# A change to a kernel

A Trainium2 kernel in raw Bass. Each change is traced through the code before it is run; then its result is given, and at the end why.

## The inputs

From the reference program:

~~~python
D_MODEL = 1024
BATCH = 1
SEQ = 128
DEPTH = 1
DEC_BATCH = 1
DEC_SEQ = 128
PAST_LEN = 128
GRID_W = 64
HGRN_HEADS = 4
HGRN_HEAD_DIM = 128
HGRN_WIDTH = HGRN_HEADS * HGRN_HEAD_DIM
HGRN_CHUNK = 64
FOURIER_GROUPS = 4
FOURIER_GROUP_DIM = 64
FOURIER_WIDTH = FOURIER_GROUPS * FOURIER_GROUP_DIM
CONV_GROUPS = 4
CONV_WIDTH = 256
CONV_K = 3
N_BRANCHES = 3
IN_SPLITS = (HGRN_WIDTH, HGRN_WIDTH, HGRN_WIDTH, HGRN_WIDTH, HGRN_WIDTH, FOURIER_WIDTH, CONV_WIDTH, CONV_WIDTH, CONV_WIDTH, N_BRANCHES * D_MODEL)
IN_COLS = sum(IN_SPLITS)
N_EXPERTS = 64
TOP_K = 8
D_EXPERT = 256
D_SHARED = 256
ROUTED_SCALE = 2.5
ALPHA = (2 * DEPTH) ** 0.25
BETA = (8 * DEPTH) ** -0.25
LN_EPS = 1e-6
RMS_EPS = 1e-6
F_MIN = 1e-30
kernel_name = 'hybrid_hgrn2_fnet_conv_moe_diffusion_step'
F32 = jnp.float32
_drawn_inputs = setup_inputs
def setup_inputs(seed: int = 0) -> dict:
    key = jax.random.key(seed)
    ks = iter(jax.random.split(key, 32))
    def nrm(shape, scale):
        return scale * jax.random.normal(next(ks), shape, F32)
    D = D_MODEL
    return {
        'x_prompt': nrm((BATCH, SEQ, D), 1.0),
        'x_sample': nrm((DEC_BATCH, DEC_SEQ, D), 1.0),
        'c': nrm((DEC_BATCH, D), 1.0),
        'state_hgrn': nrm((DEC_BATCH, DEPTH, 2, HGRN_HEADS, HGRN_HEAD_DIM, HGRN_HEAD_DIM), 0.5),
        'c_ctx': nrm((D,), 1.0),
        'w_ada': nrm((DEPTH, D, 6 * D), D ** -0.5),
        'b_ada': nrm((DEPTH, 6 * D), 0.02),
        'w_in': nrm((DEPTH, D, IN_COLS), D ** -0.5),
        'b_gate': nrm((DEPTH, N_BRANCHES * D), 0.02),
        'hgrn_lb': nrm((DEPTH, 2, HGRN_WIDTH), 1.0),
        'hgrn_norm': 1.0 + nrm((DEPTH, HGRN_WIDTH), 0.02),
        'conv_w': nrm((DEPTH, CONV_K, CONV_WIDTH), CONV_K ** -0.5),
        'w_proj_hgrn': nrm((DEPTH, HGRN_WIDTH, D), HGRN_WIDTH ** -0.5),
        'w_proj_fourier': nrm((DEPTH, FOURIER_WIDTH, D), FOURIER_WIDTH ** -0.5),
        'w_proj_conv': nrm((DEPTH, CONV_WIDTH, D), CONV_WIDTH ** -0.5),
        'w_out': nrm((DEPTH, D, D), BETA * D ** -0.5),
        'ln1_g': 1.0 + nrm((DEPTH, D), 0.02),
        'ln1_b': nrm((DEPTH, D), 0.02),
        'ln2_g': 1.0 + nrm((DEPTH, D), 0.02),
        'ln2_b': nrm((DEPTH, D), 0.02),
        'w_router': nrm((DEPTH, D, N_EXPERTS), D ** -0.5),
        'b_router': nrm((DEPTH, N_EXPERTS), 0.01),
        'w_exp_gate': nrm((DEPTH, N_EXPERTS, D, D_EXPERT), D ** -0.5),
        'w_exp_up': nrm((DEPTH, N_EXPERTS, D, D_EXPERT), D ** -0.5),
        'w_exp_down': nrm((DEPTH, N_EXPERTS, D_EXPERT, D), BETA * D_EXPERT ** -0.5),
        'w_sh_gate': nrm((DEPTH, D, D_SHARED), D ** -0.5),
        'w_sh_up': nrm((DEPTH, D, D_SHARED), D ** -0.5),
        'w_sh_down': nrm((DEPTH, D_SHARED, D), BETA * D_SHARED ** -0.5),
    }
def setup_inputs(seed=0):
    import zlib
    import numpy as np
    out = dict(_drawn_inputs(seed))
    spreads = {}
    factors = {'state_hgrn': 8.0, 'b_gate': 3.844, 'hgrn_norm': 2.837, 'ln2_g': 2.9, 'ln2_b': 2.841}
    for name, (base, spread) in spreads.items():
        noise = np.random.default_rng([zlib.crc32(name.encode()), seed]).standard_normal(out[name].shape)
        drawn = base * np.exp(spread * noise) if base else spread * noise
        out[name] = __import__('jax').numpy.asarray(drawn.astype(out[name].dtype))
    for name, factor in factors.items():
        out[name] = (out[name] * factor).astype(out[name].dtype)
    return out
~~~

## The kernel

This version passes the check below. Parts that the changes do not touch are left out, as marked.

~~~python
from contextlib import ExitStack
import numpy as np
import concourse.bass as bass
from concourse import mybir
from concourse.alu_op_type import AluOpType as ALU
F32 = mybir.dt.float32
F32R = mybir.dt.float32r
I32 = mybir.dt.int32
U8 = mybir.dt.uint8
ACT = mybir.ActivationFunctionType
AXX = mybir.AxisListType.X
P = 128
D = 1024
KD = D // P
G = 2
TOK = G * P
# ... lines 17 to 29 left out
BANK = 512
# ... lines 31 to 34 left out
SETS = 2
JOBS = 4
QUAD = JOBS * SLOTS
PIECE = 2 * D
UP_HOMES, DOWN_HOMES = 6, 6
FIXED = 4
FIXED_SETS = 2
# ... lines 42 to 44 left out
SET_LOADS = [len(groups) for groups in SET_GROUPS]
N_SETS = len(SET_LOADS)
TURNS = N_SETS // SETS
N_LOADS = sum(SET_LOADS)
FIRST_LOAD = [sum(SET_LOADS[:s]) for s in range(N_SETS + 1)]
def ranked(at_least, at_most=JOBS):
    return sum(at_least <= n <= at_most for groups in SET_GROUPS[FIXED_SETS:] for n in groups)
def set_ranks():
    ranks = [[N_EXP - 1 - e for e in range(FIRST_LOAD[s], FIRST_LOAD[s + 1])] for s in range(FIXED_SETS)]
    at = {n: ranked(n + 1) for n in range(1, JOBS + 1)}
    for groups in SET_GROUPS[FIXED_SETS:]:
        ranks.append([])
        for n in groups:
            ranks[-1].append(at[n])
# ... lines 59 to 62 left out
JOB_ATS = [i * SLOTS for groups in SET_GROUPS for n in groups for i in range(n)]
N_JOBS = len(JOB_RANKS)
ROOM_STEPS = [(ranked(n + 1), SLOTS) for n in range(JOBS - 1, 0, -1)] + [(ranked(1), SLOTS), (N_EXP - FIXED, -2 * SLOTS)]
HALF = 2 * SLOTS
LATE_ITEMS = 64
# ... lines 68 to 75 stand in the diff
def shape_constants():
    parts = []
    def put(name, a):
        at = sum(x.shape[1] for x in parts)
        CST_COLS[name] = (at, at + a.shape[1])
        full = np.zeros((P, a.shape[1]), np.float32)
        full[:a.shape[0]] = a
        parts.append(full)
# ... lines 84 to 86 left out
    put("before", (i[:, None] < i[None, :]))
# ... lines 88 to 124 left out
CH_BYTES = KD * BANK
# ... lines 126 to 130 left out
K_HALVES = [range(0, KD // 2), range(KD // 2, KD)]
# ... lines 132 to 135 left out
CHUNKS = ([("ada", c) for c in ADA_EARLY] + MIDDLE
          + [("proj_fc", 0), ("proj_hgrn", 0), ("out", 0), ("out", 1)] + [("ada", c) for c in ADA_LAST]
          + [("shared_up", 0)])
CHUNK_NO = {c: n for n, c in enumerate(CHUNKS)}
CHUNK_DMAS = {"ada": 1, "in": 1, "proj_hgrn": 1, "proj_fc": 2, "out": 1, "shared_up": 2}
# ... lines 141 to 146 left out
PRODUCTS = ([("ada", ADA_EARLY[-1])]
# ... lines 148 to 151 left out
            + [("shared", f) for f in range(2)])
# ... lines 153 to 175 left out
SCRATCH = ([("step", s) for s in range(len(STEPS))]
# ... lines 177 to 181 left out
           + [("logits",), ("count",), ("place",), ("items",), ("rows",), ("item_rows",), ("late_before",), ("late_items",)])
# ... lines 183 to 186 left out
def schedule(steps_first):
# ... lines 188 to 201 left out
    for name in stages:
        yield "stage", name
def hybrid_layer(nc, x_prompt, x_sample, c, state_hgrn, c_ctx, w_ada, b_ada, w_in, b_gate, hgrn_lb, hgrn_norm,
                 conv_w, w_proj_hgrn, w_proj_fourier, w_proj_conv, w_out, ln1_g, ln1_b, ln2_g, ln2_b, w_router,
                 b_router, w_exp_gate, w_exp_up, w_exp_down, w_sh_gate, w_sh_up, w_sh_down,
                 table, masks, pos, y_prompt, y_sample, state_new):
    ctx = ExitStack()
    with ctx:
        def sem(name):
            return ctx.enter_context(nc.semaphore(name))
# ... lines 212 to 219 left out
        down_homes = keep("down_homes", [P, DOWN_HOMES - 1, PIECE])
# ... lines 221 to 242 left out
        ident, ones, before = con("ident"), con("ones"), con("before")
# ... lines 244 to 250 left out
        mod_row = mix("mod_row", [G, 2, BANK])
        b_ada_sb = mix("b_ada_sb", [G, 2, BANK])
        mod_a = up_homes[:, 4, 0:PIECE].rearrange("p (g d) -> p g d", g=G)
        mod_b = up_homes[:, 4, PIECE:2 * PIECE].rearrange("p (g d) -> p g d", g=G)
        h_t = down_homes[:, 4, :].rearrange("p (k t) -> p k t", k=KD)
        gates = down_homes[:, 1:4, :].rearrange("p s n -> p (s n)").rearrange("p (g b d) -> p g b d", g=G, b=NB)
        fgate, kgate = [up_homes[:, 3, n * PIECE:(n + 1) * PIECE].rearrange("p (d h t) -> p d h t", d=2, h=HEADS) for n in range(2)]
        decay = down_homes[:, 0, :].rearrange("p (d h t) -> p d h t", d=2, h=HEADS)
# ... lines 259 to 274 left out
        b_gate_sb = mix("b_gate_sb", [P, BANK])
# ... lines 276 to 302 left out
        y_hi = moe("y_hi", [P, 2, BANK], F32R)
        y_lo = moe("y_lo", [P, 2, BANK], F32R)
        put_back = moe("put_back", [P, SETS, G, P], F32R)
# ... lines 306 to 309 left out
        hid_sh = moe("hid_sh", [P, 2, TOK])
        silu_g = moe("silu_g", [P, DE])
        x_g = moe("x_g", [P, KD, SETS * QUAD])
        down_extra = moe("down_extra", [P, PIECE])
        up_extra = moe("up_extra", [P, 2 * PIECE])
        pick = moe("pick", [P, G, SETS * JOBS, SLOTS], F32R)
        h_hi = moe("h_hi", [P, G, KD, P], F32R)
# ... lines 317 to 328 stand in the diff
        score, biased, left_over, chosen, weight = [
            routing[:, (KD + 1 + G * n) * N_EXP:(KD + 1 + G * (n + 1)) * N_EXP].rearrange("p (g e) -> p g e", g=G) for n in range(5)]
        top8 = moe("top8", [P, G, TOP_K])
        total_w = moe("total_w", [P, G])
# ... lines 333 to 354 left out
        bank = [ctx.enter_context(nc.psum_tensor(f"bank{n}", [P, BANK], F32)) for n in range(8)]
        product_bank, scratch_bank, o_bank = bank[0:3], bank[3:5], bank[5:7]
        acc_bank = [bank[5], bank[6], bank[7], bank[0]]
# ... lines 358 to 386 left out
        gate_ready = sem("gate_ready")
        o_ready, square_ready, ms_ready, rms_ready = sem("o_ready"), sem("square_ready"), sem("ms_ready"), sem("rms_ready")
        a_ready = sem("a_ready")
        merged_ready = sem("merged_ready")
# ... lines 391 to 397 stand in the diff
            return bank_free[n % N_ROT], n // N_ROT + 1
        def read_out(use):
            n = SCRATCH_NO[use]
            return scratch_free[n % 2], n // 2 + 1
        def rotating(product):
            own = {("ada", ADA_LAST[1]): bank[6], ("shared", 0): bank[7], ("shared", 1): bank[0]}
# ... lines 404 to 416 left out
        mixer_done = sem("mixer_done")
# ... lines 418 to 424 left out
        down_in = [sem(f"down_in{n}") for n in range(DOWN_HOMES)]
# ... lines 426 to 440 left out
        y_done, y_hi_ready, y_lo_ready, scattered = sem("y_done"), sem("y_hi_ready"), sem("y_lo_ready"), sem("scattered")
# ... lines 442 to 444 left out
        def tok(g):
            return slice(g * P, (g + 1) * P)
        def rows8(w):
            return w.rearrange("(p k) n -> p k n", k=KD)
        def tiles(w):
            return w.rearrange("(k p) n -> p k n", p=P)
# ... lines 451 to 457 left out
        def _(sp):
            def weights(n, chunk):
# ... lines 460 to 463 left out
                cols = slice(c * BANK, (c + 1) * BANK)
                if kind == "ada":
                    sp.dma_start(by_k, rows8(w_ada[0])[:, :, cols]).then_inc(s, 16)
                elif kind == "in":
                    sp.dma_start(by_k, tiles(w_in[0])[:, :, cols]).then_inc(s, 16)
                elif kind == "proj_hgrn":
                    sp.dma_start(slot.rearrange("p (k n) -> p k n", k=HEADS), tiles(w_proj_hgrn[0])).then_inc(s, 16)
                elif kind == "proj_fc":
                    half = slot.rearrange("p (b k n) -> p b k n", b=2, k=2)
                    sp.dma_start(half[:, 0], tiles(w_proj_fourier[0])).then_inc(s, 16)
                    sp.dma_start(half[:, 1], tiles(w_proj_conv[0])).then_inc(s, 16)
                elif kind == "out":
                    sp.dma_start(by_k, tiles(w_out[0])[:, :, cols]).then_inc(s, 16)
# ... lines 477 to 480 left out
            def load_up(load, e, arrives=None, parts=(0, 1)):
                at = up_home(load)
# ... lines 483 to 485 left out
            def expert_of(load):
                if load < FIXED:
                    return N_EXP - FIXED + load
                return sp.value_load(load_expert[0:1, load:load + 1], min_val=0, max_val=N_EXP - 1)
            sp.dma_start(cond_t[:, 0, :], c_ctx.rearrange("(p k) -> p k", k=KD)).then_inc(cond_in, 16)
            sp.dma_start(cond_t[:, 1, :], c[0].rearrange("(p k) -> p k", k=KD)).then_inc(cond_in, 16)
            def first_weights(half):
                n, ks = CHUNK_NO[("in", FIRST)], K_HALVES[half]
                by_k = ring[:, ring_slot(n), :].rearrange("p (k n) -> p k n", k=KD)[:, ks.start:ks.stop]
                sp.dma_start(by_k, tiles(w_in[0])[:, ks.start:ks.stop, FIRST * BANK:(FIRST + 1) * BANK]).then_inc(first_in[half], 16)
# ... lines 496 to 499 left out
            for n, chunk in enumerate(CHUNKS):
# ... lines 501 to 505 left out
                if chunk == ("shared_up", 0):
                    sp.wait_ge(mixer_done, 4)
# ... lines 508 to 525 left out
            def load_down(load, e, arrives=None):
                at = down_home(load)
                sp.dma_start(down_home_at[at], w_exp_down[0, bass.ds(e, 1)].rearrange("a (p f) n -> p (a f n)", f=2)).then_inc(arrives or down_in[at], 16)
            def ups(loads):
                for load in loads:
                    at = up_home(load)
                    if load >= UP_HOMES:
                        sp.wait_ge(up_done, set_of(load - UP_HOMES) + 1)
                    elif at < RING:
                        sp.wait_ge(chunk_used, max(n for n in range(len(CHUNKS)) if ring_slot(n) == at) + 1)
                    elif at == RING + 1:
                        sp.wait_ge(norm_ready, 2 * G)
                    load_up(load, expert_of(load))
            def loads_of(s):
                return range(FIRST_LOAD[s], FIRST_LOAD[s + 1])
# ... lines 541 to 550 stand in the diff
                        sp.wait_ge(norm_ready, 2 * G)
# ... lines 552 to 560 stand in the diff
            sp.wait_ge(table_ready, 1)
            first = FIRST_LOAD[FIXED_SETS]
            ups([first, first + 2, first + 3, first + 1])
# ... lines 564 to 569 stand in the diff
            with sp.Fori(0, more) as t:
                e = [sp.value_load(late_expert[0:1, bass.ds(t * 2 + i, 1)], min_val=0, max_val=N_EXP - 1) for i in range(2)]
                sp.wait_ge(late_up_free, val(Count(t, 1, 1)))
                for i in range(2):
                    load_up(N_LOADS + i, e[i], late_up_in[i])
# ... lines 575 to 586 left out
            for h in range(2):
                cols = slice(h * BANK, (h + 1) * BANK)
# ... lines 589 to 593 left out
        def _(pool):
            def next_bias(n):
                if n + 1 < len(ADA_ROWS):
                    if n >= 1:
                        pool.wait_ge(*evacuated(("ada", ADA_ROWS[n - 1])))
                    load_bias(n + 1)
            def store_row(n):
                pool.wait_ge(*evacuated(("ada", ADA_ROWS[n])))
                nc.gpsimd.dma_start(mod_dram[:, n * BANK:(n + 1) * BANK], mod_row[:, n % 2, :]).then_inc(mod_stored[n % 2], 16)
            def load_bias(n):
                c = ADA_ROWS[n]
                nc.gpsimd.dma_start(b_ada_sb[:, n % 2, :], b_ada[:, c * BANK:(c + 1) * BANK].rearrange("a n -> (a n)").partition_broadcast(G)).then_inc(b_ada_in[n % 2], 16)
# ... lines 606 to 612 left out
            for what, at in schedule(True):
                if what == "stage":
                    continue
                if what == "step":
                    g, n = STEPS[at]
                    if n is not None:
# ... lines 619 to 621 left out
                        for d in range(2):
                            own = lambda t: t.rearrange("p h (m a i) -> p h m a i", a=2, i=LEVELS[n])[:, :, :, d, :]
                            nc.gpsimd.tensor_tensor(own(lev_k[:, at % 2]), own(kgate[:, d, :, tok(g)]), own(lev_e[:, at % 2]),
                                                    ALU.mult).then_inc(k_ready, 1)
                elif at[0] == "ada":
# ... lines 627 to 633 left out
                elif at[1] >= 7 and at[2] == 0:
                    if at[1] > 7:
                        pool.wait_ge(*evacuated(("in", at[1] - 1, 1)))
                    c = at[1] - 7
                    nc.gpsimd.dma_start(b_gate_sb[:, :], row(b_gate[0, c * BANK:(c + 1) * BANK])).then_inc(b_gate_in, 16)
            pool.wait_ge(merged_ready, 2 * G)
            spread(2, scale2)
            nc.gpsimd.drain().then_inc(mixer_done, 1)
# ... lines 642 to 645 left out
        def _(act):
# ... lines 647 to 664 left out
            for half in range(2):
                for n in (2 * half, 2 * half + 1):
# ... lines 667 to 673 left out
                    nc.scalar.activation(mod_part[:, n % 2], rotating(("ada", ADA_EARLY[-1]))[:, :], ACT.Copy).then_inc(
                        evacuated(("ada", c))[0] if n == len(ADA_EARLY) - 1 else early_out, 1)
                act.wait_ge(mod_ready, 2 * half + 2)
                act.wait_ge(x_turned, half + 1)
                for k in K_HALVES[half]:
                    nc.scalar.activation(h_t[:, k, tok(0)], x_turned_bank(0, half)[:, k % (KD // 2) * P:(k % (KD // 2) + 1) * P], ACT.Identity,
# ... lines 680 to 709 left out
            def stage(name):
                if name == "scan output":
# ... lines 712 to 714 left out
                    for d in range(2):
                        nc.scalar.activation(lev_e[:, d], fgate[:, d, :, tok(1)], ACT.Exp).then_inc(start_exp_ready, 1)
# ... lines 717 to 734 left out
                elif name == "fourier":
                    for d in range(2):
                        from_scratch(("state", d), state_out[:, d])
                    for d in range(2):
                        act.wait_ge(*read_out(("state", d)))
# ... lines 740 to 760 left out
            act.wait_ge(*evacuated(("in", 12, 1)))
# ... lines 762 to 770 left out
            act.drain().then_inc(mixer_done, 1)
            act.wait_ge(mixer_done, 4)
# ... lines 773 to 791 left out
            def silu_shared(f):
                act.wait_ge(product_ready, PRODUCT_NO[("shared", f)] + 1)
                if f:
                    act.wait_ge(*evacuated(("shared", f - 1)))
                nc.scalar.activation(silu_sh[:, :], rotating(("shared", f))[:, 0:TOK], ACT.Silu).then_inc(silu_sh_ready, 1)
# ... lines 797 to 803 left out
            def y_high(s):
                for h in range(2):
                    act.wait_ge(y_done, val(2 * s + h + 1))
                    need(scattered, s)
                    nc.scalar.activation(y_hi[:, h, :], y_bank[h][:, :], ACT.Copy).then_inc(y_hi_ready, 1)
# ... lines 809 to 826 left out
            def late_pass(t):
# ... lines 828 to 833 left out
                for h in range(2):
                    act.wait_ge(late_y_done, val(Count(t, 2, h + 1)))
                    nc.scalar.activation(y_hi[:, h, :], y_bank[h][:, :], ACT.Copy).then_inc(late_y_hi_ready, 1)
# ... lines 837 to 869 left out
        def _(dve):
# ... lines 871 to 926 left out
            def modulation_row(n):
# ... lines 928 to 939 left out
                ins.then_inc(evacuated(("ada", c))[0], 1)
# ... lines 941 to 948 left out
            def forget(d):
                for h in range(2):
                    dve.wait_ge(*evacuated(("in", 2 + d, h)))
# ... lines 952 to 989 left out
            def take_scores(s):
# ... lines 991 to 994 left out
                if s:
                    dve.wait_ge(*read_out(("step", s - 1)))
                nc.vector.copy_predicated(scores[:, g], mask_sb[:, m:m + 1, :].broadcast_to([P, HEADS, P]),
                                          scratch(("step", s))[:, :].rearrange("p (h t) -> p h t", h=HEADS)).then_inc(scratch_free[use % 2], 1)
            def scan_step(s):
# ... lines 1000 to 1004 left out
                if n is None:
                    nc.vector.tensor_tensor(lev_k[:, s % 2], kgate[:, 0, :, tok(g)], kgate[:, 1, :, tok(g)], ALU.add).then_inc(key_sum_ready, 1)
                else:
                    dve.wait_ge(query_exp_ready, s + 1)
                    nc.vector.tensor_tensor(lev_q[:, s % 2], q_t[:, :, tok(g)], lev_eq[:, s % 2], ALU.mult).then_inc(q_ready, 1)
            def convolution():
                for p in [("in", 5, 1), ("in", 6, 0), ("in", 6, 1)]:
                    dve.wait_ge(*evacuated(p))
# ... lines 1013 to 1025 left out
            def stage(name):
                if name == "scan output":
                    for s in range(len(STEPS) - 2, len(STEPS)):
                        take_scores(s)
                    for d in range(2):
                        dve.wait_ge(start_exp_ready, d + 1)
                        nc.vector.tensor_tensor(lev_q[:, d], q_t[:, :, tok(1)], lev_e[:, d], ALU.mult).then_inc(start_q_ready, 1)
# ... lines 1033 to 1037 left out
                    for d in range(2):
                        dve.wait_ge(end_exp_ready, d + 1)
                        nc.vector.tensor_tensor(kd_sb[:, d], kgate[:, d, :, tok(0)], lev_e[:, d], ALU.mult).then_inc(end_key_ready, 1)
# ... lines 1041 to 1053 left out
            for what, at in schedule(True):
                if what == "stage":
                    stage(at)
                elif what == "step":
                    if at == 0:
                        for h in range(2):
                            dve.wait_ge(*evacuated(("in", 0, h)))
# ... lines 1061 to 1065 left out
                elif at[1] >= 7:
# ... lines 1067 to 1075 left out
                    nc.vector.tensor_tensor(gates[:, g, b, h * BANK:(h + 1) * BANK], rotating(at)[:, :], b_gate_sb[:, :],
                                            ALU.add).then_inc(evacuated(at)[0], 1)
# ... lines 1078 to 1096 left out
            nc.vector.drain().then_inc(mixer_done, 1)
# ... lines 1098 to 1132 left out
            dve.wait_ge(mixer_done, 4)
            def hidden_shared(f):
                at = ("shared", f)
                dve.wait_ge(silu_sh_ready, f + 1)
                nc.vector.tensor_tensor(hid_sh[:, f, :], silu_sh[:, :], rotating(at)[:, TOK:2 * TOK], ALU.mult).then_inc(evacuated(at)[0], 1)
            dve.wait_ge(router_in, 32)
            dve.wait_ge(*read_out(("logits",)))
# ... lines 1140 to 1171 left out
            nc.vector.drain().then_inc(table_ready, 1)
# ... lines 1173 to 1211 left out
            def hidden(s, st):
                dve.wait_ge(silu_ready, val(s + 1))
                need(turned, s)
                nc.vector.scalar_tensor_tensor(hid[:, :], silu_g[:, :], slot_gate[:, st:st + 1], gu_bank[:, DE:2 * DE], ALU.mult, ALU.mult).then_inc(hid_ready, 1)
            def places(s, st, scatters):
                need(scattered, scatters)
                nc.vector.tensor_scalar(put_back[:, st].rearrange("p g t -> p (g t)"), con("tok_row"), slot_tok[:, st:st + 1], None, ALU.is_equal).then_inc(put_back_ready, 1)
            def y_low(s):
                for h in range(2):
                    dve.wait_ge(y_hi_ready, val(2 * s + h + 1))
                    nc.vector.tensor_tensor(y_lo[:, h, :], y_bank[h][:, :], y_hi[:, h, :].bitcast(F32), ALU.subtract).then_inc(y_lo_ready, 1)
            def late_pass(t):
# ... lines 1224 to 1230 left out
                nc.vector.tensor_scalar(put_back[:, 0].rearrange("p g t -> p (g t)"), con("tok_row"), slot_tok[:, 0:1], None, ALU.is_equal).then_inc(late_put_back_ready, 1)
# ... lines 1232 to 1235 left out
                for h in range(2):
                    dve.wait_ge(late_y_hi_ready, val(Count(t, 2, h + 1)))
                    nc.vector.tensor_tensor(y_lo[:, h, :], y_bank[h][:, :], y_hi[:, h, :].bitcast(F32), ALU.subtract).then_inc(late_y_lo_ready, 1)
# ... lines 1239 to 1256 left out
            b = awaited(("late_items",))
# ... lines 1258 to 1261 left out
            taken(("late_items",), nc.vector.tensor_copy(late_weight[:, :, :], two[:, 1]))
            nc.vector.drain().then_inc(table_ready, 1)
# ... lines 1264 to 1307 left out
        def _(pe):
            mm = nc.tensor.matmul
# ... lines 1310 to 1312 left out
            def bank_for(product):
                n = PRODUCT_NO[product]
                if n >= N_ROT:
                    pe.wait_ge(bank_free[n % N_ROT], n // N_ROT)
                return rotating(product)
# ... lines 1318 to 1322 left out
            def arrived(chunk):
                slot, full = chunk_arrived(chunk)
                pe.wait_ge(ring_in[slot], full)
                return ring[:, slot, :]
            def early_modulation(n):
# ... lines 1328 to 1336 left out
                nc.tensor.drain().then_inc(chunk_used, 1)
            def first_product(half, h):
# ... lines 1339 to 1350 left out
                if half and h:
                    nc.tensor.drain().then_inc(chunk_used, 1)
            def modulation(c):
# ... lines 1354 to 1360 left out
                nc.tensor.drain().then_inc(chunk_used, 1)
# ... lines 1362 to 1366 left out
            def w_in_product(at):
# ... lines 1368 to 1384 left out
                if h == 1:
                    nc.tensor.drain().then_inc(chunk_used, 1)
# ... lines 1387 to 1398 left out
            def stage(name):
                if name == "scan output":
# ... lines 1401 to 1405 left out
                    for g in range(G):
                        pe.wait_ge(*read_out(("step", N_LEVEL_STEPS + g)))
# ... lines 1408 to 1421 left out
                elif name == "final states":
                    for d in range(2):
                        pe.wait_ge(*read_out(("ends", d)))
                        out = scratch_for(("state", d))
                        for h in range(HEADS):
                            ins = mm(out[:, h * DK:(h + 1) * DK], kd_t[:, d, h, :], value[:, 0, h * DK:(h + 1) * DK], start=True, stop=True)
                        ins.then_inc(scratch_ready, 1)
                elif name == "fourier":
                    for g in range(G):
                        pe.wait_ge(*read_out(("four1", g)))
                    out = scratch_for(("four2",))
                    for ct in range(2):
                        for g in range(G):
                            at = out[:, ct * TOK + g * P:ct * TOK + (g + 1) * P]
                            mm(at, dft[:, 2 * P:3 * P], four_f[:, g, ct, 0:P], start=True, stop=False)
                            ins = mm(at, dft[:, 3 * P:4 * P], four_f[:, g, ct, P:2 * P], start=False, stop=True)
# ... lines 1438 to 1443 left out
            def sum_parts(n):
                if n == len(ADA_EARLY) - 1:
                    pe.wait_ge(*evacuated(("ada", ADA_EARLY[n])))
# ... lines 1447 to 1453 left out
                for ct in range(BANK // P):
                    ins = mm(out[:, ct * G:(ct + 1) * G], mod_part[:, n % 2, ct * P:(ct + 1) * P], con("row_sum"), start=True, stop=True)
# ... lines 1456 to 1481 left out
            for what, at in schedule(False):
                if what == "stage":
                    stage(at)
                elif what == "step":
                    scan_scores(at)
                elif at[0] == "ada":
                    modulation(at[1])
                elif at[1] != FIRST:
                    w_in_product(at)
            pe.wait_ge(*read_out(("four2",)))
            pe.wait_ge(conv_ready, 1)
            w_fc = arrived(("proj_fc", 0)).rearrange("p (b k n) -> p b k n", b=2, k=2)
            for b in BRANCH_ORDER:
                if b == 0:
                    nc.tensor.drain().then_inc(chunk_used, 1)
                    w_a = arrived(("proj_hgrn", 0)).rearrange("p (k n) -> p k n", k=HEADS)
                for g in range(G):
                    if b == 0:
                        pe.wait_ge(*read_out(("a", g)))
                    for h in range(2):
                        cols = slice(h * BANK, (h + 1) * BANK)
                        out = bank_for(("proj", g, h, b))
# ... lines 1504 to 1506 left out
                        for k in range(n_k):
                            ins = mm(out[:, :], left[:, k, tok(g)], right[:, k, cols], start=k == 0, stop=k == n_k - 1)
                        ins.then_inc(product_ready, 1)
            nc.tensor.drain().then_inc(chunk_used, 1)
# ... lines 1511 to 1514 left out
            for g in range(G):
                for a in range(2):
                    pe.wait_ge(*read_out(("merged", g, a)))
            nc.tensor.drain().then_inc(mixer_done, 1)
            for g in range(G):
                for h in range(2):
                    w = arrived(("out", h)).rearrange("p (k n) -> p k n", k=KD)
                    out = bank_for(("out", h, g))
                    for k in range(KD):
                        ins = mm(out[:, :], h_t[:, k, tok(g)], w[:, k, :], start=k == 0, stop=k == KD - 1)
                    ins.then_inc(product_ready, 1)
                    if g == G - 1:
                        nc.tensor.drain().then_inc(chunk_used, 1)
            for c in ADA_LAST:
                modulation(c)
            def shared_up(f, g, branches, ks=range(KD)):
                for b in branches:
                    for k in ks:
                        ins = mm(rotating(("shared", f))[:, b * TOK + g * P:b * TOK + (g + 1) * P], w_up[0][:, b, k, f * P:(f + 1) * P],
                                 h_t[:, k, tok(g)], start=k == 0, stop=k == KD - 1)
                if g == G - 1 and b == 1:
                    ins.then_inc(product_ready, 1)
            w_up = []
            for g in range(G):
                for a in range(2):
                    pe.wait_ge(*((norm_ready, G + g + 1) if a else (half_norm_ready, g + 1)))
                    turn_tiles(("h2", g, a), [h2_tok[:, g, :].rearrange("p (q k) -> p k q", k=KD)[:, k] for k in range(4 * a, 4 * a + 4)])
                if g == 0:
# ... lines 1543 to 1560 stand in the diff
                mm(out[0:N_EXP, 0:1], chosen[:, g, :], ones[:, 0:1], start=g == 0, stop=g == G - 1)
            for g in range(G):
                ins = mm(out[0:N_EXP, N_EXP:2 * N_EXP], ones[:, 0:N_EXP], chosen[:, g, :], start=g == 0, stop=g == G - 1)
            ins.then_inc(scratch_ready, 1)
            out = scratch_for(("place",))
            mm(out[:, 0:N_EXP], before, chosen[:, 0, :], start=True, stop=True)
            mm(out[:, N_EXP:2 * N_EXP], ones, chosen[:, 0, :], start=True, stop=False)
            mm(out[:, N_EXP:2 * N_EXP], before, chosen[:, 1, :], start=False, stop=True).then_inc(scratch_ready, 1)
            shared_up(0, 1, [0], K_HALVES[0])
            pe.wait_ge(listed, 1)
            out = scratch_for(("items",))
            mm(out[0:1, 0:N_LOADS], con("part_no")[0:N_EXP, :], is_load[:, :], start=True, stop=True).then_inc(scratch_ready, 1)
            pe.wait_ge(*read_out(("place",)))
# ... lines 1574 to 1577 left out
            shared_up(0, 1, [0], K_HALVES[1])
            pe.wait_ge(*read_out(("rows",)))
            out = scratch_for(("item_rows",))
            for a in range(2):
                for g in range(G):
                    i = (a * G + g) * N_JOBS
                    ins = mm(out[:, i:i + N_JOBS], rows_t[:, a, g, :], of_job[:, :], start=True, stop=True)
            ins.then_inc(scratch_ready, 1)
            shared_up(0, 1, [1])
            def slot_sums(sets_before):
                need(hid_t_ready, sets_before)
                for st in range(SETS):
                    for g in range(G):
                        ins = mm(slot_sum[:, st, :], pick[:, g, JOBS * st:JOBS * (st + 1), :].rearrange("p i s -> p (i s)").bitcast(F32), sel[:, g, st, :],
                                 start=g == 0, stop=g == G - 1)
                ins.then_inc(slot_summed, 1)
            def gather(j, sets_before):
# ... lines 1595 to 1597 left out
                for p in range(4):
# ... lines 1599 to 1602 left out
                    for u in range(2):
                        for part in (h_hi, h_lo):
                            for g in range(G):
                                ins = mm(y_bank[p % 2][:, u * SETS * QUAD:(u + 1) * SETS * QUAD], part[:, g, 2 * p + u, :], pick[:, g].rearrange("p i s -> p (i s)"),
                                         start=part is h_hi and g == 0, stop=part is h_lo and g == G - 1)
                    ins.then_inc(gathered, 1)
            def pieces(groups):
                owners = [i for i, n in enumerate(groups) for _ in range(n)]
                m = groups[0] if len(set(groups)) == 1 else 1
                for at in range(0, JOBS, m):
                    where = {} if m == JOBS else {"tile_position": (0, at * SLOTS)}
                    yield owners[at], slice(at * SLOTS, (at + m) * SLOTS), where
            def up_tiles(st, groups, loads):
                w = [up_home_at[up_home(load)].rearrange("p (b k n) -> p k b n", b=2, k=KD) for load in loads]
                for k in range(KD):
                    for i, slots, where in pieces(groups):
                        yield mm(gu_bank[slots, :].rearrange("p (b n) -> p b n", b=2),
                                 x_g[:, k, st * QUAD + slots.start:st * QUAD + slots.stop], w[i][:, k],
                                 start=k == 0, stop=k == KD - 1, **where)
            def up(s, st, gathered_turns):
                loads = range(FIRST_LOAD[s], FIRST_LOAD[s + 1])
# ... lines 1624 to 1626 left out
                for load in loads:
                    pe.wait_ge(up_in[up_home(load)], 32 * (load // UP_HOMES + 1))
                for ins in up_tiles(st, SET_GROUPS[s], loads):
# ... lines 1630 to 1639 left out
            def down_tiles(h, groups, loads):
                w = [down_home_at[down_home(load)] for load in loads]
                for f in range(2):
                    for i, slots, where in pieces(groups):
                        yield mm(y_bank[h][slots, :], hid_t[:, f, slots],
                                 w[i][:, f * D + h * BANK:f * D + (h + 1) * BANK], start=f == 0, stop=f == 1, **where)
            def down(s, free):
# ... lines 1647 to 1668 stand in the diff
                pe.wait_ge(late_pick_ready, val(n + 1))
                for b in range(2):
                    for k in range(KD // 2):
                        for part in (h_hi, h_lo):
                            for g in range(G):
                                ins = mm(y_bank[b][:, k * QUAD:(k + 1) * QUAD], part[:, g, b * KD // 2 + k, :], pick[:, g, 0:JOBS, :].rearrange("p i s -> p (i s)"),
                                         start=part is h_hi and g == 0, stop=part is h_lo and g == G - 1)
                    ins.then_inc(late_gathered, 1)
            def late_pass(t):
                loads = [N_LOADS, N_LOADS + 1]
                for g in range(G):
                    ins = mm(slot_sum[:, 0, :], pick[:, g, 0:JOBS, :].rearrange("p i s -> p (i s)").bitcast(F32), sel[:, g, 0, :],
# ... lines 1681 to 1688 left out
                nc.tensor.drain().then_inc(late_up_free, 1)
# ... lines 1690 to 1701 left out
                nc.tensor.drain().then_inc(late_down_free, 1)
                pe.wait_ge(late_put_back_ready, val(Count(t, 1, 1)))
                pe.wait_ge(late_y_lo_ready, val(Count(t, 2, 2)))
                for g in range(G):
                    for ins in scatter_tiles(0, g):
# ... lines 1707 to 1713 left out
            def frees_late(s, home_count, freed):
                if s == set_of(N_LOADS + 1 - home_count):
                    nc.tensor.drain().then_inc(freed, 1)
# ... lines 1717 to 1720 left out
            pe.wait_ge(*evacuated(("ada", ADA_LAST[0])))
            up(0, 0, 1)
            shared_up(1, 1, [0, 1])
            nc.tensor.drain().then_inc(chunk_used, 1)
            nc.tensor.drain().then_inc(split_free, 1)
            pe.wait_ge(*evacuated(("ada", ADA_LAST[1])))
            pe.wait_ge(late_counted, 1)
            for g in range(G):
                pe.wait_ge(a_ready, g + 1)
            out = scratch_for(("late_before",))
            mm(out[0:N_EXP, 0:1], before[0:N_EXP, 0:N_EXP], n_chunks[0:N_EXP, :], start=True, stop=True)
# ... lines 1732 to 1740 stand in the diff
            mm(out[:, LATE_ITEMS:2 * LATE_ITEMS], ones[0:N_EXP, :], at_late[:, :], start=True, stop=True)
            for a in range(2):
                for g in range(G):
# ... lines 1744 to 1755 stand in the diff
                if j > 1:
                    up(2 * j - 1, 1, j)
                gather(j, 2 * j - 1)
                if j > 1:
                    scatter(2 * j - 3, 1)
                down(2 * j - 2, x_out(j + 1))
# ... lines 1762 to 1767 stand in the diff
            late_gather(0)
            up(N_SETS - 1, 1, TURNS)
            down(N_SETS - 2, [(late_x_ready, 1), (late_x_ready, 2)])
            turn_hidden(N_SETS - 1, TURNS)
# ... lines 1772 to 1775 left out
            for g in range(G):
                for ins in scatter_tiles(1, g):
# ... lines 1778 to 1782 left out
_INS = ['x_prompt', 'x_sample', 'c', 'state_hgrn', 'c_ctx', 'w_ada', 'b_ada', 'w_in', 'b_gate', 'hgrn_lb', 'hgrn_norm',
        'conv_w', 'w_proj_hgrn', 'w_proj_fourier', 'w_proj_conv', 'w_out', 'ln1_g', 'ln1_b', 'ln2_g', 'ln2_b',
        'w_router', 'b_router', 'w_exp_gate', 'w_exp_up', 'w_exp_down', 'w_sh_gate', 'w_sh_up', 'w_sh_down']
# ... lines 1786 to 1797 left out
~~~

## The check

Each version is built for the chip and then run in the instruction-level simulator with its race detector on. The run must end, and the outputs must be finite and agree with the reference within bounds. A version can fail by a data race, a semaphore race, a deadlock, NaN or inf, wrong values, a read of memory that it has not written, or a refusal by the build. The simulator fills memory that was never written with NaN and refuses most reads of bytes that still belong to an earlier tile.

## Change 1, to the kernel above

~~~diff
--- before.py
+++ after.py
@@ -68,8 +68,13 @@
 LATE_CHUNKS = (TOK + HALF - 1) // HALF
 def up_home(load):
     return (3, 5, 0, 1, 4, 2)[load % UP_HOMES]
+SHARED_SET = 7
+SHARED_AT = FIRST_LOAD[SHARED_SET]
+def down_no(load):
+    return load + (load >= SHARED_AT)
 def down_home(load):
-    return (load + 1) % DOWN_HOMES
+    return (down_no(load) + 1) % DOWN_HOMES
+SHARED_HOME = (SHARED_AT + 1) % DOWN_HOMES
 def set_of(load):
     return next(s for s in range(N_SETS) if load < FIRST_LOAD[s + 1])
 CST_COLS = {}
@@ -317,12 +322,12 @@
         h_lo = moe("h_lo", [P, G, KD, P], F32R)
         sel = moe("sel", [P, G, SETS, JOBS + 1])
         silu_sh = moe("silu_sh", [P, TOK])
-        shared_down = down_homes[:, 0, :].rearrange("p (k n) -> p k n", k=2)
         up_home_at = [up_homes[:, n, :] for n in range(UP_HOMES - 1)] + [up_extra[:, :]]
         last_home = up_home_at[up_home(N_LOADS - 1)]
         gate2 = last_home[:, 0:PIECE].rearrange("p (g d) -> p g d", g=G)
         ln2_rows = [last_home[:, PIECE + n * D:PIECE + (n + 1) * D] for n in range(2)]
         down_home_at = [down_homes[:, 0, :], down_extra[:, :]] + [down_homes[:, n, :] for n in range(1, 5)]
+        shared_down = down_home_at[SHARED_HOME].rearrange("p (k n) -> p k n", k=2)
         routing = x_g[:, :, :].rearrange("p k s -> p (k s)")
         w_rt = routing[:, 0:KD * N_EXP].rearrange("p (k e) -> p k e", k=KD)
         b_rt = routing[:, KD * N_EXP:(KD + 1) * N_EXP]
@@ -391,7 +396,7 @@
         ln1_in = sem("ln1_in")
         state_stored = sem("state_stored")
         silu_sh_ready = sem("silu_sh_ready")
-        shared_down_in, shared_down_used = sem("shared_down_in"), sem("shared_down_used")
+        shared_down_used = sem("shared_down_used")
         dve_step, act_step = sem("dve_step"), sem("act_step")
         def evacuated(product):
             n = PRODUCT_NO[product]
@@ -541,10 +546,13 @@
             def downs(loads):
                 for load in loads:
                     at = down_home(load)
-                    if load >= DOWN_HOMES:
-                        sp.wait_ge(y_done, 2 * (set_of(load - DOWN_HOMES) + 1))
+                    before = down_no(load) - DOWN_HOMES
+                    if before == SHARED_AT:
+                        sp.wait_ge(shared_down_used, 1)
+                    elif before >= 0:
+                        sp.wait_ge(y_done, 2 * (set_of(before - (before > SHARED_AT)) + 1))
                     elif at == 0:
-                        sp.wait_ge(shared_down_used, 1)
+                        sp.wait_ge(mixer_done, 4)
                     elif at == DOWN_HOMES - 1:
                         sp.wait_ge(split_free, 1)
                     elif at == 2:
@@ -552,9 +560,11 @@
                     elif at > 2:
                         sp.wait_ge(h_lo_ready, G)
                     load_down(load, expert_of(load))
+            def shared_down_load():
+                sp.wait_ge(y_done, 2 * (set_of(SHARED_AT - DOWN_HOMES) + 1))
+                sp.dma_start(shared_down, tiles(w_sh_down[0])).then_inc(down_in[SHARED_HOME], 16)
             load_up(1, expert_of(1), parts=[1])
             ups([2])
-            sp.dma_start(shared_down, tiles(w_sh_down[0])).then_inc(shared_down_in, 16)
             downs([0])
             ups([3])
             downs([1, 2, 3])
@@ -564,6 +574,8 @@
             downs([first])
             for s in range(FIXED_SETS + 1, N_SETS):
                 ups(loads_of(s)[s == FIXED_SETS + 1:])
+                if s - 1 == SHARED_SET:
+                    shared_down_load()
                 downs(loads_of(s - 1)[s == FIXED_SETS + 1:])
             downs(loads_of(N_SETS - 1))
             more = late_set_count(sp)
@@ -1543,18 +1555,16 @@
                     pe.wait_ge(router_in, 32)
                     pe.wait_ge(a_ready, 1)
                 else:
-                    shared_up(1, 0, [0], K_HALVES[0])
+                    bank_for(("shared", 0))
+                    w_up.append(arrived(("shared_up", 0)).rearrange("p (b k n) -> p b k n", b=2, k=KD))
+                    shared_up(0, 0, [0])
                 for k in range(KD):
                     if k % (KD // 2) == 0:
                         pe.wait_ge(*read_out(("h2", g, 2 * k // KD)))
                     ins = mm(scratch(("logits",))[:, g * N_EXP:(g + 1) * N_EXP], h_t[:, k, tok(g)], w_rt[:, k, :], start=k == 0, stop=k == KD - 1)
-                if g == 0:
-                    bank_for(("shared", 0))
-                    w_up.append(arrived(("shared_up", 0)).rearrange("p (b k n) -> p b k n", b=2, k=KD))
-                    shared_up(0, 0, [0, 1])
             ins.then_inc(scratch_ready, 1)
-            shared_up(1, 0, [0], K_HALVES[1])
-            shared_up(1, 0, [1])
+            shared_up(0, 0, [1])
+            shared_up(1, 0, [0, 1])
             pe.wait_ge(chosen_ready, 1)
             out = scratch_for(("count",))
             for g in range(G):
@@ -1647,22 +1657,22 @@
                 loads = range(FIRST_LOAD[s], FIRST_LOAD[s + 1])
                 pe.wait_ge(hid_t_ready, s + 1)
                 for load in loads:
-                    pe.wait_ge(down_in[down_home(load)], 16 * (load // DOWN_HOMES + 1))
+                    pe.wait_ge(down_in[down_home(load)], 16 * (down_no(load) // DOWN_HOMES + 1))
                 for h in range(2):
                     need(*free[h])
                     for ins in down_tiles(h, SET_GROUPS[s], loads):
                         pass
                     ins.then_inc(y_done, 1)
                 frees_late(s, DOWN_HOMES, late_down_free)
-            def scatter_tiles(st, g):
+            def scatter_tiles(st, g, first=False):
                 for h in range(2):
                     for y in (y_hi, y_lo):
-                        yield mm(acc_bank[2 * g + h][:, :], put_back[:, st, g, :], y[:, h, :], start=False, stop=True, skip_group_check=True)
+                        yield mm(acc_bank[2 * g + h][:, :], put_back[:, st, g, :], y[:, h, :], start=first and y is y_hi, stop=True, skip_group_check=True)
             def scatter(s, st):
                 pe.wait_ge(put_back_ready, s + 1)
                 pe.wait_ge(y_lo_ready, 2 * s + 2)
                 for g in range(G):
-                    for ins in scatter_tiles(st, g):
+                    for ins in scatter_tiles(st, g, s == 0):
                         pass
                 ins.then_inc(scattered, 1)
             def late_gather(n):
@@ -1732,9 +1742,6 @@
             mm(out[0:1, 1:2], n_chunks[0:N_EXP, :], ones[0:N_EXP, 0:1], start=True, stop=True).then_inc(scratch_ready, 1)
             turn_hidden(0, 1)
             up(1, 1, 1)
-            for f in range(2):
-                pe.wait_ge(*evacuated(("shared", f)))
-            pe.wait_ge(shared_down_in, 16)
             pe.wait_ge(late_listed, 1)
             out = scratch_for(("late_items",))
             mm(out[0:1, 0:LATE_ITEMS], con("part_no")[0:N_EXP, :], of_late[:, :], start=True, stop=True)
@@ -1744,12 +1751,17 @@
                     i = (2 + a * G + g) * LATE_ITEMS
                     ins = mm(out[:, i:i + LATE_ITEMS], rows_t[:, a, g, :], of_late[:, :], start=True, stop=True)
             ins.then_inc(scratch_ready, 1)
-            for g, h in ((0, 0), (1, 0), (1, 1), (0, 1)):
-                if (g, h) == (0, 1):
-                    pe.wait_ge(*read_out(("late_items",)))
-                for f in range(2):
-                    ins = mm(acc_bank[2 * g + h][:, :], hid_sh[:, f, tok(g)], shared_down[:, f, h * BANK:(h + 1) * BANK], start=f == 0, stop=f == 1)
-            nc.tensor.drain().then_inc(shared_down_used, 1)
+            def shared_product():
+                pe.wait_ge(down_in[SHARED_HOME], 16 * (SHARED_AT // DOWN_HOMES + 1))
+                for g in range(G):
+                    for h in range(2):
+                        for f in range(2):
+                            mm(acc_bank[2 * g + h][:, :], hid_sh[:, f, tok(g)], shared_down[:, f, h * BANK:(h + 1) * BANK],
+                               start=False, stop=True, skip_group_check=True)
+                nc.tensor.drain().then_inc(shared_down_used, 1)
+            for f in range(2):
+                pe.wait_ge(*evacuated(("shared", f)))
+            pe.wait_ge(*read_out(("late_items",)))
             for m in mod_stored:
                 pe.wait_ge(m, 16 * len(ADA_ROWS) // 2)
             for j in range(1, TURNS):
@@ -1762,6 +1774,8 @@
                 turn_hidden(2 * j - 1, j + 1)
                 up(2 * j, 0, j + 1)
                 scatter(2 * j - 2, 0)
+                if 2 * j - 1 == SHARED_SET:
+                    shared_product()
                 down(2 * j - 1, y_out(2 * j - 2))
                 turn_hidden(2 * j, j + 1)
             scatter(N_SETS - 3, 1)
~~~

### Trace

1. Hunks in order.
- (a) New `SHARED_SET = 7`, `SHARED_AT`, `down_no`, `SHARED_HOME`; `down_home` now goes by `down_no`.
- (b) `shared_down` moves from `down_homes[:, 0, :]` to `down_home_at[SHARED_HOME]`.
- (c) Semaphore `shared_down_in` goes.
- (d) `downs` gets new waits.
- (e) `shared_down_load` replaces the early DMA and posts to `down_in[SHARED_HOME]`.
- (f) SP issues it in trip s = 8.
- (g) The `shared_up` pieces are reordered around the logits.
- (h) `down` waits by `down_no`; `scatter_tiles` gets `first`.
- (i) The PE's early shared-down product goes; its waits move.
- (j) `shared_product` runs in the turn with `2 * j - 1 == 7`, accumulating into `acc_bank`.

2. Names and shapes. `FIRST_LOAD` stands above the new constants. `down_home_at` is built just before `shared_down` uses it. A home has PIECE = 2048 fp32 per partition, either `down_extra` or a row of `down_homes`; "p (k n) -> p k n" with k=2 gives [128, 2, 1024], the shape of `tiles(w_sh_down[0])`. The operands stay fp32. No buffer is added, so no space sum is needed.

3. Does the slot numbering give each home one owner? Take A = SHARED_AT; `SET_GROUPS` is left out, so A has no printed value. Loads below A have slot = load; the shared matrix has slot A; load A has slot A+1. Home is (slot+1) mod 6 throughout, so the previous owner of any slot is slot - 6. In `downs`, `before = down_no(load) - DOWN_HOMES`. For `before == SHARED_AT` the owner is the shared matrix, and the wait is `shared_down_used` at 1. For `before > SHARED_AT` the owner is load before - 1, as `before - (before > SHARED_AT)` says. Below A it is load before. Load A+5 has slot A+6, the one that waits for the shared product. The mapping is exact.

4. First trips. Load 0 takes home 1 (`down_extra`), loads 1, 2, 3 take homes 2, 3, 4, load 4 takes home 5, load 5 takes home 0. `FIXED = 4` loads fill two sets, so set 7 begins well past load 6, each set having at least one load. If A were below 6, `SHARED_AT - DOWN_HOMES` would be negative; four loads before set 2 plus at least one in each of sets 2 to 6 give A >= 9.

5. Load 5 used to wait for the old shared matrix in home 0 and now waits `mixer_done` 4. Who else holds home 0? `decay` aliases it. The old shared DMA itself went there after the chunk loop's `sp.wait_ge(mixer_done, 4)`, and the mixer's four drains feed that count. With the old DMA gone there is nothing else printed to overwrite.

6. Arrival counts. `down_in[home]` is awaited at `16 * (down_no(load) // DOWN_HOMES + 1)`. Slots 0 to 5 give 16, 6 to 11 give 32, and the shared slot gives `16 * (SHARED_AT // DOWN_HOMES + 1)`, on the same numbering. Could two DMAs in flight fill one count, which the Trainium skill's DMA page warns about? The shared DMA is issued after `y_done` reaches `2 * (set_of(A - 6) + 1)`, which the PE reaches only after its own wait on the former load's arrival. The next DMA into that home follows `shared_down_used`, which follows the shared arrival wait. One DMA per home at a time.

7. Does `shared_down_used` prove the reads over? It is posted by `nc.tensor.drain().then_inc(shared_down_used, 1)` after the eight matmuls; the PSUM page of the Trainium skill says a drain waits for the engine to go idle. That closes the write-after-read.

8. Deadlock, middle trip. SP in s = 8: `ups(loads_of(8))`, the shared load, `downs(loads_of(7))`. PE at j = 4: up(7), gather, scatter(5), down(6), turn, up(8), scatter(6), `shared_product`, down(7). The shared load needs `y_done` for a set at most 6, reached by down(6), which comes before the product. Set 7 has at most 4 loads, slots A+1 to A+4, whose previous owners are A-5 to A-2, sets up to 6. Nothing there needs down(7).

9. Next trip: s = 9 issues ups(9) and downs(8). Load A+5 lies in set 8 or later and waits for the product of j = 4, whose inputs are all issued in s = 8. The other set-8 loads have previous owners in set 7 at most, since the shift leaves at least five loads of distance and a set has at most four. The PE reaches down(7) at the end of j = 4, and down(8) comes in j = 5. No circle.

10. Last trip and late passes. `frees_late` uses `set_of(N_LOADS + 1 - home_count)`, load N_LOADS-5. All those loads are far above A if there are about 64 loads, so the shift is uniform: slots of N_LOADS and N_LOADS+1 follow loads N_LOADS-6 and N_LOADS-5. Lines 575 to 586 are left out; whether they take homes by `down_home` is not visible. The turn j = 4 exists only if TURNS exceeds 4; about 64 loads at four or fewer loads a set would give about 16 sets or more.

11. Accumulation. Is the accumulator initialised once the shared product is late? `scatter(s, st)` passes `s == 0`; scatter(0, 0) is in j = 1, before scatter(1, 1) in j = 2. For each of banks 5, 6, 7, 0 the first matmul has `start=first and y is y_hi` true and covers [128, 512], the whole bank. By the PSUM page, its flag clears the bits, overwrites, and sets them; y_lo then adds. `put_back` columns without a token give zeros, so every element is defined. Four banks, one group each, so no clear touches another's sum. Late passes call `scatter_tiles(0, g)` with first False. `shared_product` with start False adds twice per bank onto set bits.

12. Are the four banks free at scatter(0)? The waits on `evacuated(("shared", f))` (banks 7 and 0) and `read_out(("late_items",))` now stand before the turns; bank 6's `ADA_LAST[1]` wait precedes `late_before`. The old code wrote bank 5 without waiting for `late_items`; the new code waits for it before all. `hid_sh` is complete by the same evacuation waits and has its own buffer.

13. Could moving the shared evacuation waits past the late-items matmuls collide? Those matmuls go to `scratch_for(("late_items",))`. The `scratch` definition is left out, so its late bank is not printed; the previous order already let `late_items` run before bank 6's accumulator and after the shared waits. If that scratch lay in bank 7 or 0, the move would matter. The old code wrote (0,0), (1,0), (1,1), i.e. banks 5, 7 and 0, before the `late_items` read, and held only (0,1), bank 6, for it. That excludes 7 and 0.

14. Reordered `shared_up`. In g = 1: `bank_for(("shared", 0))`, `arrived`, `shared_up(0, 0, [0])`, then logits, then `shared_up(0, 0, [1])`, `shared_up(1, 0, [0, 1])`. `h_t` for g = 0 was read-waited in the g = 0 logits loop. `w_up` is filled before its first use. A start for b = 1 clears bits in a bank whose b = 0 sum is already whole. The later split `shared_up(0, 1, [0], K_HALVES[0])` and `K_HALVES[1]` has no other start in bank 7 between. Bank 0 is first written after the same `bank_for`, later than before. The product order 0 then 1 holds, so `product_ready` keeps its meaning.

15. Weighing. No fault was found on the printed lines. The riskiest new access is the shared matrix landing in an expert's home; `sp.wait_ge(y_done, 2 * (set_of(SHARED_AT - DOWN_HOMES) + 1))` before it and `sp.wait_ge(shared_down_used, 1)` after it close it. The remaining doubt is the unseen late lines. The forecast is a pass.

Verdict before the run: it passes the check (chance of passing: 87 in 100).

### Result

The version passed the check. It also gave the right result on a Trainium2 chip.

## Why change 1 passed

A near version failed with a data race:

~~~text
RaceCondition: Single-core race (core 0)
READ(down_extra) without proper synchronization with prior op WRITE(down_extra) that updates down_in1 to 96, but this READ only waited on down_in1 >= 80. The prior op is SDMA packets on HWDGE queue of SP (qSPDynamicHW) engines 0,1,2,3,4,5,6,7,8,9,10,11,12,13,14,15 (#139 on engine 0).
Prior Instruction I-969 :  SP DMACopy out=[dt.float32@down_extra_set:[[2048, 128], [1, 2048]], R64[SP_bcreg0_lo:SP_bcreg0_hi]] in=[dt.float32@in_w_exp_down_set:R[SP_tmp_967][[2048, 128], [1, 2048]], R64[SP_bcreg0_lo:SP_bcreg0_hi]] queue=qSPDynamicHW mode=Copy oob_is_err=True cce_op=AluOpType.bypass single_packet=False ant_dge_precooked=True  update:S[down_in1]+=16
[cut]
~~~

From that version to this one:

~~~diff
--- before.py
+++ after.py
@@ -1658,5 +1658,5 @@
                 pe.wait_ge(hid_t_ready, s + 1)
                 for load in loads:
-                    pe.wait_ge(down_in[down_home(load)], 16 * (load // DOWN_HOMES + 1))
+                    pe.wait_ge(down_in[down_home(load)], 16 * (down_no(load) // DOWN_HOMES + 1))
                 for h in range(2):
                     need(*free[h])
~~~

The easiest place to break was the arrival count. The shared matrix takes slot `SHARED_AT` in the cycle of six homes, so every load from `SHARED_AT` on sits one slot later. Its home comes from `down_no(load)`, and the count awaited must too: `16 * (down_no(load) // DOWN_HOMES + 1)`.

The near version kept `load // DOWN_HOMES`. Past `SHARED_AT` the two quotients differ only for loads with remainder 5 modulo 6, which land in home (load + 2) mod 6 = 1, that is `down_extra`. The message names the same pair: a wait of `down_in1 >= 80` against a DMA that raises it to 96. A count of 96 is slot 30, hence load 29, likely; 29 // 6 + 1 = 5 gives 80, while 30 // 6 + 1 = 6 gives 96. With 80, the matmul of `down_tiles` could read before the expert's matrix had landed.

The rule comes from the message and from the Trainium skill's page on DMA: once the full increment has arrived, the data has landed, and a lower count of that semaphore does not show it. Reuse of the shared matrix's home is guarded separately by `sp.wait_ge(shared_down_used, 1)`, posted on a drain. The chip run of this version was right; no chip run of the near version is shown.

The trace in hindsight. Step 6 decided it, with step 3: it put arrival counts and homes on one numbering, slots 0 to 5 giving 16 and 6 to 11 giving 32, the very line that the near version got wrong. It did not single out home 1 as the only home that the old formula miscounts.

Step 10 rested on left-out late lines for homes and counts, and step 13 inferred the scratch bank from the old write order, though `scratch_bank` is printed as `bank[3:5]` and the left-out part is `scratch` itself. The pass settles both doubts for the check's inputs. Step 3 left `SHARED_AT` without a value; the message only shows, likely, that it is at most 29.

To carry over. When a change inserts an extra transfer into a rotating set of buffers, check that the home, the previous owner's wait and the arrival count all use the shifted slot number, trying the loads where the two quotients differ.
